# A change to a kernel

A Trainium2 kernel in raw Bass. Each change is traced through the code before it is run; then its result is given, and at the end why.

## The inputs

From the reference program:

~~~python
D_MODEL = 1024
BATCH = 1
SEQ = 1024
DEPTH = 2
N_HEADS = 8
HEAD_DIM = 64
ATT_WIDTH = N_HEADS * HEAD_DIM
POOL_GROUPS = 4
POOL_WIDTH = D_MODEL - ATT_WIDTH
POOL_GROUP_DIM = POOL_WIDTH // POOL_GROUPS
POOL_WINDOWS = (2, 4, 8, 16)
MIX_WIDTH = ATT_WIDTH + POOL_WIDTH
IN_WIDTH = 3 * ATT_WIDTH + POOL_WIDTH
DILATED_BRANCHES = ((128, 1), (512, 4), (2048, 16))
ROT_DIM = HEAD_DIM // 4
ROPE_THETA = 500000.0
N_EXPERT_GROUPS = 4
EXPERTS_PER_GROUP = 4
N_EXPERTS = N_EXPERT_GROUPS * EXPERTS_PER_GROUP
TOP_K_IN_GROUP = 2
D_EXPERT = D_MODEL // 4
RMS_EPS = 1e-6
NEG_INF = -1e30
kernel_name = "hybrid_dilated_attn_pool_hiermoe"
_drawn_inputs = setup_inputs
def setup_inputs(seed: int = 0) -> dict:
    key = jax.random.key(seed)
    ks = jax.random.split(key, 16)
    f32 = jnp.float32
    nrm = lambda k, shape: jax.random.normal(k, shape, dtype=f32)
    return {
        "x": nrm(ks[0], (BATCH, SEQ, D_MODEL)),
        "norm1_gain": 1.0 + 0.02 * nrm(ks[1], (DEPTH, D_MODEL)),
        "w_in": nrm(ks[2], (DEPTH, D_MODEL, IN_WIDTH)) * D_MODEL ** -0.5,
        "q_norm_gain": 1.0 + 0.02 * nrm(ks[3], (DEPTH, HEAD_DIM)),
        "k_norm_gain": 1.0 + 0.02 * nrm(ks[4], (DEPTH, HEAD_DIM)),
        "w_pool": nrm(ks[5], (DEPTH, POOL_GROUPS, POOL_GROUP_DIM, POOL_GROUP_DIM)) * POOL_GROUP_DIM ** -0.5,
        "pool_scale": 1.0 + 0.02 * nrm(ks[6], (DEPTH, POOL_WIDTH)),
        "w_out": nrm(ks[7], (DEPTH, MIX_WIDTH, D_MODEL)) * MIX_WIDTH ** -0.5,
        "norm2_gain": 1.0 + 0.02 * nrm(ks[8], (DEPTH, D_MODEL)),
        "w_group": nrm(ks[9], (DEPTH, D_MODEL, N_EXPERT_GROUPS)) * D_MODEL ** -0.5,
        "b_group": 0.01 * nrm(ks[10], (DEPTH, N_EXPERT_GROUPS)),
        "w_router": nrm(ks[11], (DEPTH, D_MODEL, N_EXPERTS)) * D_MODEL ** -0.5,
        "b_router": 0.01 * nrm(ks[12], (DEPTH, N_EXPERTS)),
        "w_gate": nrm(ks[13], (DEPTH, N_EXPERTS, D_MODEL, D_EXPERT)) * D_MODEL ** -0.5,
        "w_up": nrm(ks[14], (DEPTH, N_EXPERTS, D_MODEL, D_EXPERT)) * D_MODEL ** -0.5,
        "w_down": nrm(ks[15], (DEPTH, N_EXPERTS, D_EXPERT, D_MODEL)) * D_EXPERT ** -0.5,
    }
def setup_inputs(seed=0):
    import zlib
    import numpy as np
    out = dict(_drawn_inputs(seed))
    spreads = {}
    factors = {'q_norm_gain': 6.743, 'k_norm_gain': 8.0, 'b_group': 2.873, 'b_router': 4.261}
    for name, (base, spread) in spreads.items():
        noise = np.random.default_rng([zlib.crc32(name.encode()), seed]).standard_normal(out[name].shape)
        drawn = base * np.exp(spread * noise) if base else spread * noise
        out[name] = __import__('jax').numpy.asarray(drawn.astype(out[name].dtype))
    for name, factor in factors.items():
        out[name] = (out[name] * factor).astype(out[name].dtype)
    return out
~~~

## The kernel

This version passes the check below. Parts that the changes do not touch are left out, as marked.

~~~python
import math
from contextlib import ExitStack
import numpy as np
import concourse.bass as bass
from concourse import mybir
P = 128
DEPTH, SEQ, D = 2, 1024, 1024
HEADS, HD = 8, 64
ATT = HEADS * HD
NG, GD = 4, 128
POOL_WINDOWS = (2, 4, 8, 16)
BRANCHES = ((128, 1), (512, 4), (2048, 16))
ROT, THETA = HD // 4, 500000.0
EG, EPG = 4, 4
NE, FE = EG * EPG, 256
EPS = 1e-6
NEG = -1e30
T = SEQ // P
K = D // P
PAIRS = HEADS // 2
BLOCKS = (2 * SEQ - NE) // P + NE
ROWS = BLOCKS * P
NR = EG + NE
C_MASK, C_ID, C_LOW, C_ONE = 0, SEQ, SEQ + P, SEQ + 2 * P
# ... lines 25 to 35 left out
G1, G2, PSC = 0, K, 2 * K
ROWS_A = HEADS * T
GQK = 2 * K + NG
BIAS_R = GQK + 2 * HD
NPAR = BIAS_R + NR
# ... lines 41 to 43 left out
OUT_ROWS = SEQ + ROWS
BIAS = BLOCKS
def shape_constants():
    c = np.zeros((P, C_ALL), np.float32)
    row = np.arange(P)[:, None]
    dist = (T - 1) * P + row - np.arange(SEQ)[None, :]
# ... lines 50 to 52 left out
    c[:, C_MASK:C_MASK + SEQ] = np.where(count > 0, np.log(np.maximum(count, 1)), NEG)
# ... lines 54 to 57 left out
    ang = np.arange(SEQ, dtype=np.float32)[:, None] * inv_freq.astype(np.float32)[None, :]
# ... lines 59 to 69 left out
    c[:, C_SPARE:C_SPARE + 32] = SEQ + 1 + P * np.minimum(np.arange(32), BLOCKS - 1)[None, :] + row
# ... lines 71 to 73 left out
def trunk(nc, x, norm1_gain, w_in, q_norm_gain, k_norm_gain, w_pool, pool_scale, w_out,
# ... lines 75 to 80 left out
    with ctx:
# ... lines 82 to 86 left out
        token_rows = nc.dram_tensor("token_rows", (SEQ, D), f32, kind="Internal").ap()
        xr_start = -(-nc.sbuf_base // 32) * 32
        xr = sb("x_res", [P, T, D])
        PAD = 16
        AT_V = 4 * K * 512
        AT_U = AT_V + T * ATT
        AT_K = AT_U + NG * (PAD + SEQ)
        AT_Q = AT_K + 4 * SEQ
        big_start = -(-nc.sbuf_base // 32) * 32
        big = sb("big", [P, AT_Q + 4 * SEQ])
# ... lines 97 to 100 left out
        uT = big[:, AT_U:AT_K].rearrange("p (g s) -> p g s", g=NG)
        kT_r = big[:, AT_K:AT_Q]
        qT_r = big[:, AT_Q:AT_Q + 4 * SEQ]
# ... lines 104 to 109 left out
        par = sb("par", [P, NPAR])
        wr_all = sb("wr_all", [P, DEPTH * K * NR + P])
        wpool = sb("wpool", [P, NG, GD])
        st = sb("st", [P, 160])
        gate_w = sb("gate_w", [P, 2, T])
        row_tok = sb("row_tok", [P, 32], i32)
        block_e = sb("block_e", [P, 32], i32)
        start_i = sb("start_i", [P, NE + 1], i32)
# ... lines 118 to 124 stand in the diff
        list_bits = A[:, 7744:7840].bitcast(i32).rearrange("p (k b) -> p k b", k=3)
        list_gate = A[:, 7840:7872]
        row_dst = A[:, 7872:7904].bitcast(i32)
        raw_in = [u_flat.rearrange("p (k n) -> p k n", k=K), W[:, 3, :, :], kT_r.rearrange("p (k n) -> p k n", k=K),
                  u_flat.rearrange("p (k n) -> p k n", k=K)]
        w_in_hi = [part(f"w_in_hi{i}", 2 * i * K * 512, K * 512) for i in range(2)]
# ... lines 131 to 139 left out
        assert AT_E + SLOTS * E_ALL <= AT_Q + 4 * SEQ
# ... lines 141 to 153 left out
        u_nat = A[:, 7168:7680].rearrange("p (g c) -> p g c", g=NG)
        H1 = 3 * SEQ
        AT_H1 = 4 * K * 512 - H1
        q_parts = [part("q_parts0", AT_A, SEQ), part("q_parts1", AT_H1, SEQ)]
        k_high = [part("k_high0", AT_A + 4096, SEQ), part("k_high1", AT_H1 + SEQ, SEQ)]
        k_low = [part("k_low0", AT_A + 5120, SEQ), part("k_low1", AT_H1 + 2 * SEQ, SEQ)]
        att = kT_r.rearrange("p (a t c) -> p a t c", a=PAIRS, c=P)
        prT = ring(2048, SEQ, inner=P)
        pr = [A[:, at:at + SEQ] for at in (1024, 6144, 7168)]
        xs2 = ring(2048, D)
        h2T = ring(4096, D, inner=P)
        in_row = [A[:, 6144:6656].bitcast(f16).rearrange("p (t r) -> p t r", r=P),
                  wpool[:, :, :].rearrange("p g c -> p (g c)").bitcast(f16).rearrange("p (t r) -> p t r", r=P)]
# ... lines 167 to 205 left out
        pooled = sem("pooled")
# ... lines 207 to 210 left out
        s_done = sem("s_done")
# ... lines 212 to 221 left out
        pm_done = sem("pm_done")
        poolT_ready = sem("poolT_ready")
# ... lines 224 to 257 left out
        gu_split = sem("gu_split")
# ... lines 259 to 264 left out
        dn_done = sem("dn_done")
# ... lines 266 to 269 left out
        s_passed = sem("s_passed")
        def upto(l, per_layer, n):
            return l * per_layer + n + BIAS
# ... lines 273 to 280 left out
        s_wpool = sem("s_wpool")
# ... lines 282 to 313 left out
        def block_steps(eng, used, body, maybe, skip):
# ... lines 315 to 319 left out
            def group(t, m, n):
                with eng.If(used > t):
# ... lines 322 to 342 left out
        SURE = (2 * SEQ // P - 1) // RING
        SPARE = BLOCKS - 2 * SEQ // P
# ... lines 345 to 357 left out
        for name, n in (("lg", T * NR), ("M", T * NE), ("Ms", T * NE), ("OH", 2 * T * NE), ("rank", NR), ("goh", EG),
                        ("rel", 2 * T), ("rb", 2 * T), ("row", 4), ("pick", 4 * NE), ("ge", T * EG), ("ee", T * EG),
                        ("gm", T), ("gs", T), ("pt", T), ("dm", T), ("e2", T), ("rd", T), ("m12", 2 * T),
                        ("te", NE), ("start", NE), ("blk", 2 * T)):
# ... lines 362 to 369 left out
        def R(name, inner=None):
            return places[name].rearrange("p (a b) -> p a b", b=inner) if inner else places[name]
        ROW_PARAMS = ((norm1_gain, G1, K), (norm2_gain, G2, K), (pool_scale, PSC, NG))
        block = ctx.enter_context(nc.Block())
        @block.sync
        def _(sp):
# ... lines 376 to 380 left out
            def load_in(l, i, c):
                win = w_in[ds(l, 1), :, :].rearrange("a (k p) n -> p (a k) n", p=P)
                for g in range(2):
                    k = slice(g * K // 2, (g + 1) * K // 2)
                    sp.dma_start(raw_in[i][:, k, :], win[:, k, c * 512:(c + 1) * 512]).then_inc(s_win[i][g], 16)
# ... lines 386 to 388 left out
            load_in(0, 1, 2)
            sp.dma_start(cst[:, C_ID + P:C_ALL], consts[:, C_ID + P:C_ALL]).then_inc(s_cst, 16)
            for l in range(DEPTH):
                for src, at, n in ((q_norm_gain, GQK, HD), (k_norm_gain, GQK + HD, HD), (b_group, BIAS_R, EG),
                                   (b_router, BIAS_R + EG, NE)):
                    sp.dma_start(par_all[:, l, at:at + n], src[l, :].partition_broadcast(P)).then_inc(s_par, 16)
            sp.wait_ge(s_ms, 2)
            with sp.Fori(0, DEPTH) as l:
# ... lines 397 to 410 stand in the diff
                    for i in range(RING):
                        sp.wait_ge(s_xg[i], l * (16 * USES[i]))
                        sp.sem_inc(s_passed, 1)
                    for t in range(2, 2 + RING):
                        sp.dma_start(xr[:, t, :], out[t * P:(t + 1) * P, :]).then_inc(s_again[t], 16)
                    for t in range(2, 2 + RING):
# ... lines 417 to 419 left out
                    sp.sem_inc(s_passed, 1)
# ... lines 421 to 425 left out
                sp.wait_ge(pm_done, upto(l, 2 * NG, 0))
                sp.sem_inc(s_passed, 1)
                sp.wait_ge(gates_listed, upto(l, 1, 0))
                sp.sem_inc(s_passed, 1)
                sp.dma_start(wpool[:, :, :], w_pool[ds(l, 1), :, :, :].rearrange("a g c e -> c (a g) e"))\
                    .then_inc(s_wpool, 16)
                sp.wait_ge(rows_t, 1)
                sp.wait_ge(x_ready, upto(l, T, T))
                load_in(l, 2, 1)
                sp.wait_ge(win_split, upto(l, 8, 2))
                load_in(l, 3, 3)
# ... lines 437 to 449 left out
                    sp.dma_start(w_dn[slot],
                                 w_down.rearrange("l e (k p) f -> p (l e) k f", p=P)[:, ds(l * NE + e, 1), :, :]
                                 .rearrange("p a k f -> p (a k) f")).then_inc(s_dn[slot], 16)
                def report_gu(e):
                    sp.wait_ge(s_gu[slot_of(e)], l * (32 * (NE // SLOTS)) + 32 * (e // SLOTS + 1))
                    sp.sem_inc(gu_loaded, 1)
# ... lines 456 to 462 stand in the diff
                    load_gu(e)
                    load_dn(e)
                report_gu(0)
                report_dn(0)
                sp.wait_ge(op_done, upto(l, T, T))
                for e in range(2, SLOTS):
# ... lines 469 to 474 left out
                sp.sem_inc(s_passed, 1)
                for e in range(SLOTS, NE + 2):
                    if e < NE:
                        ended = sp.value_load(start_i[0:1, e - SLOTS + 1:e - SLOTS + 2], min_val=0, max_val=BLOCKS)
                        sp.wait_ge(gu_split, upto(l, 2 * BLOCKS, 2 * ended))
                        sp.sem_inc(s_passed, 1)
# ... lines 481 to 484 left out
                    if d >= SLOTS:
                        ended = sp.value_load(start_i[0:1, d - SLOTS + 1:d - SLOTS + 2], min_val=0, max_val=BLOCKS)
                        sp.wait_ge(dn_done, upto(l, BLOCKS, ended))
                        sp.sem_inc(s_passed, 1)
# ... lines 489 to 492 left out
                with sp.If(l < DEPTH - 1):
                    ended = sp.value_load(start_i[0:1, NE - 3:NE - 2], min_val=0, max_val=BLOCKS)
                    sp.wait_ge(dn_done, upto(l, BLOCKS, ended))
                    load_in((l + 1) % DEPTH, 0, 0)
        @block.gpsimd
        def _(pool):
# ... lines 499 to 502 left out
            for s in (x_ready, pooled, wo_split):
# ... lines 504 to 521 left out
            with pool.Fori(0, DEPTH) as l:
                ch.restart()
                pool.wait_ge(t_evac, upto(l, 3 * T, 3 * T))
                sA = W[:, 2, :, :].rearrange("p k n -> p (k n)")[:, 0:PAD + SEQ]
                sB = W[:, 2, :, :].rearrange("p k n -> p (k n)")[:, 1280:1280 + PAD + SEQ]
                pool.wait_ge(z_done, upto(l, 4 * T, 4 * T))
                pool.sem_inc(s_passed, 1)
                nc.gpsimd.memset(sA[:, 0:PAD], 0.0)
                nc.gpsimd.memset(uT[:, :, 0:PAD], 0.0)
                ch.link(nc.gpsimd.memset(sB[:, 0:PAD], 0.0))
                def pool_group(g):
                    win = POOL_WINDOWS[g]
                    u = uT[:, g, :]
                    src, step, bufs = u, 1, [sA, sB]
                    while step < win:
                        dst = bufs[0]
                        bufs.reverse()
                        ch.link(nc.gpsimd.tensor_tensor(out=dst[:, PAD:], in0=src[:, PAD:],
                                                        in1=src[:, PAD - step:PAD + SEQ - step], op=ALU.add))
# ... lines 541 to 543 left out
                    ch.link(nc.gpsimd.tensor_tensor(out=src[:, PAD:PAD + n], in0=src[:, PAD:PAD + n],
                                                    in1=cst[:, C_INV:C_INV + n], op=ALU.mult))
                    ch.link(nc.gpsimd.tensor_scalar(src[:, PAD + n:], src[:, PAD + n:], 1.0 / win, None, ALU.mult))
                    ins = nc.gpsimd.tensor_tensor(out=u[:, PAD:], in0=src[:, PAD:], in1=u[:, PAD:],
                                                  op=ALU.subtract)
                    ins.then_inc(pooled, 1)
                    pool.wait_ge(pooled, upto(l, NG, g + 1))
                    pool.sem_inc(s_passed, 1)
                for g in range(NG):
# ... lines 553 to 561 left out
                for h in range(2):
                    pool.wait_ge(s_wout[h], (l + 1) * 16)
                    pool.sem_inc(s_passed, 1)
                split_out(0, 0, K * 512).then_inc(wo_split, 1)
                split_out(1, 0, K * 512 - H1)
                pool.wait_ge(s_done, upto(l, 16 * PAIRS, 16 * PAIRS))
                pool.sem_inc(s_passed, 1)
                split_out(1, K * 512 - H1, K * 512).then_inc(wo_split, 1)
                pool.wait_ge(rows_known, upto(l, 1, 1))
                for i in range(2):
                    pool.wait_ge(s_tok[i], (l + 1) * (16 * (T // 2)) + 1)
                    pool.sem_inc(s_passed, 1)
                def load_rows(j, slot, m):
                    if not first(j):
                        pool.wait_ge(xtm_done, upto(l, BLOCKS, j - RING + 1))
                        pool.wait_ge(s_xg[slot], l * (16 * USES[slot]) + 16 * m)
                        pool.sem_inc(s_passed, 1)
                    pool.indirect_dma_start(
                        out=xg[slot], out_offset=None, in_=token_rows,
                        in_offset=bass.IndirectOffsetOnAxis(ap=row_tok[:, j:j + 1], axis=0),
                        bounds_check=SEQ - 1, oob_is_err=False).then_inc(s_xg[slot], 16)
                def add_rows(j):
                    pool.wait_ge(may_add, j + 1)
                    pool.wait_ge(y0_ready, upto(l, BLOCKS, j + 1))
                    pool.sem_inc(s_passed, 1)
                    pool.wait_ge(y1_ready, upto(l, BLOCKS, j + 1))
                    pool.sem_inc(s_passed, 1)
# ... lines 589 to 592 left out
                pool.sem_inc(s_passed, 1)
# ... lines 594 to 600 left out
                pool.sem_inc(s_passed, 1)
# ... lines 602 to 604 left out
        def _(a_):
# ... lines 606 to 630 left out
            def first_gain(l):
                sc.activation(par[:, G1:G1 + K], par_flat[:, ds(l * NPAR + G1, K)], ACT.Copy).then_inc(gain_in, 1)
# ... lines 633 to 642 left out
            with a_.Fori(0, DEPTH) as l:
                ch.restart()
                a_.wait_ge(x_ready, upto(l, T, 1))
                sc.activation(par[:, K:NPAR], par_flat[:, ds(l * NPAR + K, NPAR - K)], ACT.Copy).then_inc(params, 1)
                def evac_turned(h, t, n):
                    at = tile_of(h * T + t) * P
                    dst, bank = ((qT[:, :, at:at + P], 6), (kT[:, :, at:at + P], 6),
                                 (uT[:, :, PAD + at:PAD + at + P], 7))[n]
# ... lines 651 to 654 left out
                def q_top(p, a):
                    own, other = heads(a)
                    sc.activation(q_parts[a][own, :], qT[own, p, :], ACT.Copy).then_inc(q_high_in, 1)
                def k_top(p, a, c=slice(0, SEQ)):
                    own, other = heads(a)
                    sc.activation(k_high[a][own, c], kT[own, p, c], ACT.Copy).then_inc(k_high_in, 1)
                def k_other(p, a):
                    own, other = heads(a)
                    sc.activation(k_high[a][other, :], kT[own, p, :], ACT.Copy).then_inc(k_copied, 1)
                def in_act(t, par_, h):
# ... lines 665 to 684 left out
                    if h and last(t, T):
                        a_.wait_ge(t_evac, upto(l, 3 * T, 3 * T - 2))
                        k_top(0, 0, slice(P, SEQ))
# ... lines 688 to 705 left out
                def exp(m):
                    i, b = m % T, m % 2
                    nk = (i + 1) * P
                    a_.wait_ge(sm_ready, upto(l, ROWS_A, m + 1))
# ... lines 710 to 712 left out
                def att_evac(p):
                    for h in range(2):
                        a_.wait_ge(at_done, upto(l, 2 * PAIRS, p * 2 + h + 1))
                        sc.activation(attT[:, p, h * 512:(h + 1) * 512], ps[:, 4 + h, :], ACT.Copy).then_inc(at_ev, 1)
                exp(0)
                for m in range(ROWS_A):
# ... lines 719 to 722 left out
                    a_.wait_ge(pt0_done, upto(l, ROWS_A, m + 1))
                    if m >= 2:
                        a_.wait_ge(pv_done, upto(l, ROWS_A, m - 1))
# ... lines 726 to 729 left out
                    if n == 0:
                        a_.wait_ge(s_done, upto(l, ROWS_A, p * 16))
# ... lines 732 to 736 left out
                    if p < PAIRS - 1:
                        if n == 10:
                            k_other(p + 1, 0)
                        if n == 8:
                            a_.wait_ge(s_done, upto(l, ROWS_A, p * 16 + 8))
# ... lines 742 to 750 left out
                def cat_high(t, par_):
# ... lines 752 to 754 left out
                    sc.activation(cat_hi[par_][:, 4:8, :], poolT[:, :, ds(t * P, P)], ACT.Copy).then_inc(cat_top, 1)
                a_.wait_ge(at_ev, upto(l, 2 * PAIRS, 2 * PAIRS))
                a_.wait_ge(pv_done, upto(l, 16 * PAIRS, 16 * PAIRS))
                a_.wait_ge(poolT_ready, upto(l, 2 * NG, 2 * NG))
# ... lines 759 to 779 left out
                def moe_down(t, slot, m):
                    a_.wait_ge(dn_done, upto(l, BLOCKS, t + 1))
                    if not first(t):
                        a_.wait_ge(s_add, upto_added(l, t))
                        a_.sem_inc(s_passed, 1)
# ... lines 785 to 807 left out
                def maybe_down(t, slot, m):
                    with a_.If(used > t):
                        a_.wait_ge(silu_done, upto(l, BLOCKS, t + 1))
                        a_.wait_ge(aT_ready, upto(l, BLOCKS, t + 1))
                        if not last(t, BLOCKS):
                            a_.wait_ge(gu_split, upto(l, 2 * BLOCKS, 2 * t + (4 if near_end(t, BLOCKS) else 5)))
# ... lines 814 to 816 left out
                        a_.sem_inc(s_passed, 1)
# ... lines 818 to 822 left out
                def maybe_act(t, slot, m):
                    with a_.If(used > t):
# ... lines 825 to 840 left out
                a_.sem_inc(s_passed, 1)
                used = a_.value_load(start_i[0:1, NE:NE + 1], min_val=2 * SEQ // P, max_val=BLOCKS)
                e1 = expert_of(1)
                for i in range(2):
                    a_.wait_ge(s_tok[i], (l + 1) * (16 * (T // 2)) + 1)
                    a_.sem_inc(s_passed, 1)
                a_.wait_ge(s_base, (l + 1) * (16 * T))
                a_.sem_inc(s_passed, 1)
# ... lines 849 to 859 left out
                block_steps(a_, used, moe_act, maybe_act, skip_act)
# ... lines 861 to 872 left out
        def _(dve):
            ve = nc.vector
            ch = Chain(dve, s_dve)
            for s in (staged, win_split, r_ready, hT_ready, var_ready, zqk_free, qk_ready, sm_ready, pt1_ev, o_ev,
                      poolT_ready, cat_ready, x_upd, xs2_ready, h2T_ready, logits, ge_ready, dm_ready, chosen, placed, located, rows_known, routed,
                      xgT_ready, a_ready, y0_ready, gate_parts, gu_split):
                dve.sem_inc(s, BIAS)
            ch.link(ve.memset(wr_all[:, DEPTH * K * NR:], 0.0))
            def rsqrt(ss, sd, r, tmp, scale):
                ch.link(ve.tensor_scalar(tmp, ss, scale, EPS, ALU.mult, ALU.add))
                ch.link(ve.reciprocal(r, sd))
                ch.link(ve.tensor_tensor(out=tmp, in0=tmp, in1=r, op=ALU.mult))
                ch.link(ve.tensor_tensor(out=tmp, in0=tmp, in1=r, op=ALU.mult))
                ch.link(ve.tensor_scalar(tmp, tmp, -0.5, 1.5, ALU.mult, ALU.add))
                ch.link(ve.tensor_tensor(out=r, in0=tmp, in1=r, op=ALU.mult))
            def times_gain(dst, gain, banks, waited):
                for h in range(2):
                    ins = ve.tensor_tensor(out=dst[:, 4 * h:4 * h + 4, :],
                                           in0=ps[:, banks + h, :].rearrange("p (a c) -> p a c", c=P),
                                           in1=spread(gain[:, 4 * h:4 * h + 4], P), op=ALU.mult)
# ... lines 893 to 897 left out
            def gain1(l, n):
                dve.wait_ge(xt_done, upto(l, TURNS, turns_to(n)))
                hi, lo = hT_hi[tile_of(n) % 2], hT_lo[tile_of(n) % 2]
                for h in range(2):
                    ins = ve.tensor_tensor(out=hi[:, 4 * h:4 * h + 4, :],
                                           in0=ps[:, h, :].rearrange("p (a c) -> p a c", c=P),
                                           in1=spread(par[:, G1 + 4 * h:G1 + 4 * h + 4], P), op=ALU.mult)
                ch.link(ins)
                for k in range(K):
                    ins = ve.scalar_tensor_tensor(out=lo[:, k, :], in0=ps[:, k // 4, (k % 4) * P:(k % 4 + 1) * P],
                                                  scalar=par[:, G1 + k:G1 + k + 1], in1=hi[:, k, :].bitcast(f32),
                                                  op0=ALU.mult, op1=ALU.subtract)
# ... lines 910 to 917 left out
            def first_q_low(l):
                dve.wait_ge(q_high_in, upto(l, 2 * PAIRS, 1))
                ve.tensor_tensor(out=q_parts[0][HD:P, :], in0=qT[0:HD, 0, :],
# ... lines 921 to 936 left out
            def norm_qk(l, t, par_, h):
# ... lines 938 to 940 left out
                ch.link(ve.tensor_scalar(st[:, 16:24], st[:, 16:24], 1.0 / HD, EPS, ALU.mult, ALU.add))
# ... lines 942 to 946 left out
                ch.link(ve.tensor_tensor(out=tmp, in0=var, in1=r, op=ALU.mult))
                ch.link(ve.tensor_tensor(out=tmp, in0=tmp, in1=r, op=ALU.mult))
                ch.link(ve.tensor_scalar(tmp, tmp, -0.5 * scale, 1.5 * scale, ALU.mult, ALU.add))
                ch.link(ve.scalar_tensor_tensor(out=r, in0=tmp, scalar=st[:, 128 + tile_of(n):129 + tile_of(n)], in1=r,
                                                op0=ALU.mult, op1=ALU.mult))
# ... lines 952 to 956 left out
                ve.tensor_tensor(out=z, in0=ps[:, 2 + 2 * par_, :].rearrange("p (h c) -> p h c", c=HD),
                                 in1=spread(r, HD), op=ALU.mult).then_inc(zqk_free, 1)
                dve.wait_ge(zqk_free, upto(l, 2 * T, n + 1))
                g = par[:, GQK + HD * h:GQK + HD * (h + 1)].unsqueeze(1).to_broadcast([P, HEADS, HD])
                ch.link(ve.tensor_tensor(out=z, in0=z, in1=g, op=ALU.mult))
# ... lines 962 to 964 left out
                ve.tensor_tensor(out=rope[:, 0, :, :], in0=z[:, :, 0:ROT], in1=table(C_COS, 0, ROT), op=ALU.mult)
                ve.tensor_tensor(out=rope[:, 1, :, 0:half], in0=z[:, :, half:ROT], in1=table(C_SIN, 0, half), op=ALU.mult)
                ch.link(ve.tensor_tensor(out=rope[:, 1, :, half:ROT], in0=z[:, :, 0:half],
                                         in1=table(C_SIN, half, half), op=ALU.mult))
# ... lines 969 to 980 left out
            with dve.Fori(0, DEPTH) as l:
# ... lines 982 to 984 left out
                def k_lower(p, a, n, c=slice(0, SEQ)):
                    own = slice(HD * a, HD * (a + 1))
                    dve.wait_ge(k_high_in, upto(l, 2 * PAIRS + 1, n))
                    return ve.tensor_tensor(out=k_low[a][own, c], in0=kT[own, p, c],
                                            in1=k_high[a][own, c].bitcast(f32), op=ALU.subtract)
                def first_copy(c):
                    return ve.tensor_copy(k_high[0][HD:P, c], kT[0:HD, 0, c])
                def q_low(p, a, n):
                    own, other = slice(HD * a, HD * (a + 1)), slice(HD * (1 - a), HD * (2 - a))
                    dve.wait_ge(q_high_in, upto(l, 2 * PAIRS, n + 1))
                    ve.tensor_tensor(out=q_parts[a][other, :], in0=qT[own, p, :],
                                     in1=q_parts[a][own, :].bitcast(f32), op=ALU.subtract)
                for n, c in enumerate((slice(P, SEQ), slice(0, P))):
# ... lines 998 to 1003 left out
                def mask(m):
                    n, i, b = m % 16, m % T, m % 2
                    nk = (i + 1) * P
                    if m >= 3:
# ... lines 1008 to 1010 left out
                        else:
                            dve.wait_ge(pt0_done, upto(l, ROWS_A, j + 1))
                    dve.wait_ge(s_done, upto(l, ROWS_A, m + 1))
                    dve.sem_inc(s_passed, 1)
                    ve.tensor_tensor_reduce(
                        out=pr[m % 3][:, 0:nk], in0=ps[:, 2 * b:2 * b + 2, :].rearrange("p a c -> p (a c)")[:, 0:nk],
                        in1=cst[:, C_MASK + SEQ - nk:C_MASK + SEQ], scale=-1.0, scalar=3.0e38, op0=ALU.add,
                        op1=ALU.min, accum_out=st[:, 64 + n:65 + n]).then_inc(sm_ready, 1)
                def half_evac(m):
                    i, b = m % T, m % 2
                    dve.wait_ge(pt1_done, upto(l, 8 * PAIRS, 4 * (m // T) + i - 3))
                    if m >= 2:
                        dve.wait_ge(pv_done, upto(l, ROWS_A, m - 1))
                    ve.tensor_copy(prT[b][:, 4:i + 1, :], ps[:, 5, 0:(i - 3) * P]
                                   .rearrange("p (a c) -> p a c", c=P)).then_inc(pt1_ev, 1)
                def over_sum(hd):
                    p, a = hd // 2, hd % 2
                    den, r = st[:, 80 + T * a:80 + T * (a + 1)], st[:, 112 + T * a:112 + T * (a + 1)]
                    dve.wait_ge(p_ready, upto(l, ROWS_A, T * hd + T))
                    ch.link(ve.reciprocal(r, den))
                    dve.wait_ge(pv_done, upto(l, ROWS_A, T * hd + T))
# ... lines 1032 to 1037 stand in the diff
                for m in range(ROWS_A):
                    p, n = m // 16, m % 16
                    if m + 2 < ROWS_A:
                        mask(m + 2)
                    if m % T >= 4:
# ... lines 1043 to 1048 stand in the diff
                            q_low(q, a, 2 * q + a)
# ... lines 1050 to 1060 stand in the diff
                    if 0 < t < T - 1:
                        dve.wait_ge(ranked, upto(l, T, t))
                    ve.scalar_tensor_tensor(out=R("lg", NR)[:, ds(t, 1), :],
                                            in0=ps[:, 6 + par_, 0:NR].unsqueeze(1),
                                            scalar=st[:, 8 + par_:9 + par_] if last(t, T) else 1.0,
                                            in1=par[:, BIAS_R:BIAS_R + NR].unsqueeze(1), op0=ALU.mult,
                                            op1=ALU.add).then_inc(logits, 1)
                def gain2(t, par_):
                    dve.wait_ge(xt2_done, upto(l, T, t + 1))
                    if last(t, T):
                        times_gain(h2T[par_], par[:, G2:G2 + K], 4, h2T_ready)
                    else:
                        ve.tensor_copy(h2T[par_], ps[:, 4:6, :].rearrange("p a (k n) -> p (a k) n", n=P)).then_inc(h2T_ready, 1)
                def cat_low(t, par_):
                    dve.wait_ge(cat_top, upto(l, T, t + 1))
                    for c, src in ((0, attT), (4, poolT)):
# ... lines 1077 to 1087 left out
                def choose(t):
# ... lines 1089 to 1095 left out
                    tt(R("beats", 32), R("beats", 32),
                       cst[:, C_BEATS:C_BEATS + 32].unsqueeze(1).to_broadcast([P, NR // 4, 32]), ALU.mult)
# ... lines 1098 to 1101 left out
                    ve.scalar_tensor_tensor(out=R("M", NE)[:, t, :].rearrange("p (g e) -> p g e", e=EPG), in0=places,
                                            scalar=2.0, in1=group, op0=ALU.is_lt, op1=ALU.mult).then_inc(chosen, 1)
                    for k in range(2):
                        ins = ve.scalar_tensor_tensor(out=OH[:, t, k, :].rearrange("p (g e) -> p g e", e=EPG), in0=places,
                                                      scalar=float(k), in1=group, op0=ALU.is_equal, op1=ALU.mult)
# ... lines 1107 to 1114 left out
                def place(a, b):
# ... lines 1116 to 1119 left out
                    tt(pick, OH[:, a:b, :, :], ranks.unsqueeze(2).to_broadcast([P, n, 2, NE]), ALU.mult)
# ... lines 1121 to 1127 left out
                    ch.link(ve.scalar_tensor_tensor(out=row, in0=rb[:, a:b, :], scalar=-float(P), in1=rel[:, a:b, :],
                                                    op0=ALU.mult, op1=ALU.add))
# ... lines 1130 to 1134 left out
                def out_dve(t, par_, m):
# ... lines 1136 to 1155 left out
                    ve.scalar_tensor_tensor(out=xs2[par_], in0=xr[:, t, :], scalar=r, in1=gain2_row,
                                            op0=ALU.mult, op1=ALU.mult).then_inc(xs2_ready, 1)
# ... lines 1158 to 1168 left out
                ch.link(ve.tensor_reduce(R("te"), big, AX.X, ALU.add))
                big = R("tmp")[:, 0:NE * NE].rearrange("p (e f) -> p e f", f=NE)
                tt(big, R("te").unsqueeze(1).to_broadcast([P, NE, NE]),
                   cst[:, C_LT:C_LT + NE * NE].rearrange("p (e f) -> p e f", f=NE), ALU.mult)
# ... lines 1173 to 1175 left out
                tt(big, OH, R("start").unsqueeze(1).unsqueeze(1).to_broadcast([P, T, 2, NE]), ALU.mult)
# ... lines 1177 to 1180 left out
                ve.tensor_tensor(out=in_block, in0=R("tmp2", 32), in1=spread(cst[:, C_TOK:C_TOK + 2 * T], 32),
                                 op=ALU.mult).then_inc(located, 1)
# ... lines 1183 to 1187 left out
                ch.link(ve.tensor_scalar(R("spare"), ps[:, 2, 0:32], 0.0, float(2 * SEQ), ALU.is_equal, ALU.mult))
# ... lines 1189 to 1191 left out
                ch.link(ve.tensor_tensor(out=start_i[:, NE:NE + 1], in0=R("start")[:, NE - 1:NE],
                                         in1=R("te")[:, NE - 1:NE], op=ALU.add))
# ... lines 1194 to 1200 left out
                dve.sem_inc(s_passed, 1)
                picked = R("picked").rearrange("p (t k e) -> p t k e", k=2, e=NE)
                tt(picked, OH, el.unsqueeze(2).to_broadcast([P, T, 2, NE]), ALU.mult)
# ... lines 1204 to 1207 left out
                tt(R("spare"), R("spare"), cst[:, C_SPARE:C_SPARE + 32], ALU.mult)
                ch.link(ve.scalar_tensor_tensor(out=row_dst[:, :], in0=ps[:, 2, 0:32], scalar=-1.0, in1=R("spare"),
                                                op0=ALU.add, op1=ALU.add))
                def gu_low(raw, t, slot, h):
                    dve.wait_ge(gu_top, upto(l, 2 * BLOCKS, 2 * t + h + 1))
                    i = (2 * slot + h) % 3
                    ve.tensor_tensor(out=gu_lo[i], in0=raw, in1=gu_hi[i].bitcast(f32), op=ALU.subtract)\
                        .then_inc(gu_split, 1)
# ... lines 1216 to 1229 left out
                tt(gate_w[:, 0, :], R("rd"), R("pt"), ALU.mult)
                tt(gate_w[:, 1, :], gate_w[:, 0, :], R("e2"), ALU.mult)
                rows_evac(0)
                dve.wait_ge(s_base, (l + 1) * (16 * T))
                dve.sem_inc(s_passed, 1)
# ... lines 1235 to 1241 left out
                for k in range(3):
                    ins = ve.tensor_tensor(out=in_gate[:, :, k, :], in0=R("tmp3", 32), in1=spread(parts[:, k, :], 32),
                                           op=ALU.mult)
                ins.then_inc(gate_parts, 1)
                used = dve.value_load(start_i[0:1, NE:NE + 1], min_val=2 * SEQ // P, max_val=BLOCKS)
                def y_evac(t, slot, m):
                    dve.wait_ge(dn_done, upto(l, BLOCKS, t + 1))
# ... lines 1249 to 1258 left out
                def moe_dve(t, slot, m):
# ... lines 1260 to 1268 left out
                    ve.scalar_tensor_tensor(out=act, in0=ps[:, 2, FE:2 * FE], scalar=list_gate[:, ds(t, 1)], in1=sg,
                                            op0=ALU.mult, op1=ALU.mult).then_inc(a_ready, 1)
# ... lines 1271 to 1278 left out
                def maybe_evac(t, slot, m):
                    with dve.If(used > t):
# ... lines 1281 to 1285 left out
                        dve.sem_inc(s_passed, 1)
                    with dve.Else():
                        dve.sem_inc(y0_ready, 1)
                def maybe_dve(t, slot, m):
                    with dve.If(used > t):
                        moe_dve(t, slot, m)
                    with dve.Else():
                        maybe_evac(t - 1, *before(slot, m))
                        if not last(t, BLOCKS):
                            dve.sem_inc(xgT_ready, 1)
                            dve.sem_inc(gu_split, 1 if near_end(t, BLOCKS) else 2)
                        dve.sem_inc(a_ready, 1)
                def skip_dve(t, m, n):
                    maybe_evac(t - 1, 0, m)
                    dve.sem_inc(xgT_ready, rows_ahead(t, n))
                    dve.sem_inc(gu_split, halves_ahead(t, n))
                    dve.sem_inc(a_ready, n)
                    dve.sem_inc(y0_ready, n - 1)
                block_steps(dve, used, moe_dve, maybe_dve, skip_dve)
# ... lines 1305 to 1318 left out
        def _(pe):
            te = nc.tensor
            for s in (xt_done, z_done, tqk_done, s_done, pt0_done, pt1_done, pv_done, at_done, pm_done,
                      op_done, xt2_done, rt_done, ranked, counted, listed, gates_listed, xtm_done, gu_done, gu_half, a_t_done, dn_done):
# ... lines 1323 to 1325 left out
            te.transpose(ps[:, 7, 0:DEPTH * GQK], par_rows, ident[0:DEPTH * GQK, 0:DEPTH * GQK]).then_inc(rows_t, 1)
            def transposes(bank, srcs):
                for i, src in enumerate(srcs):
                    ins = te.transpose(ps[:, bank + i // 4, (i % 4) * P:(i % 4 + 1) * P], src, ident)
# ... lines 1330 to 1332 left out
            with pe.Fori(0, DEPTH) as l:
# ... lines 1334 to 1337 left out
                def z(par_, i, split, turned):
                    hi = w_in_hi[i].rearrange("p (k n) -> p k n", k=K)
                    lo = w_in_lo[i].rearrange("p (k n) -> p k n", k=K)
                    for k in range(K):
                        if split is not None and k % (K // 2) == 0:
                            pe.wait_ge(win_split, upto(l, 8, 2 * split + k // (K // 2) + 1))
                        for n, (a, b) in enumerate(((hT_hi, hi), (hT_hi, lo), (hT_lo, hi))):
                            ins = te.matmul(ps[:, 2 + 2 * par_ + i, :], a[turned][:, k, :], b[:, k, :],
# ... lines 1346 to 1352 left out
                def turn_u(t):
                    pe.wait_ge(u_copied, upto(l, T, t + 1))
                    transposes(7, [u_nat[:, g, :] for g in range(NG)]).then_inc(tqk_done, 1)
# ... lines 1356 to 1387 left out
                pe.sem_inc(s_passed, 1)
                def scores(m):
# ... lines 1390 to 1394 left out
                    if m >= 2:
                        pe.wait_ge(sm_ready, upto(l, ROWS_A, m - 1))
                    nk = (i + 1) * P
                    for c in range(0, nk, 512):
                        w = min(512, -(-(nk - c) // 256) * 256)
                        te.matmul(ps[:, 2 * b + c // 512, 0:w], q_parts[a][:, i * P:(i + 1) * P],
                                  k_high[a][:, c:c + w], start=True, stop=False)
                        ins = te.matmul(ps[:, 2 * b + c // 512, 0:w], q_parts[a][:, i * P:(i + 1) * P],
                                        k_low[a][:, c:c + w], start=False, stop=True)
                    ins.then_inc(s_done, 1)
                def probs_t(m):
                    i, b = m % T, m % 2
                    pe.wait_ge(p_ready, upto(l, ROWS_A, m + 1))
                    pe.wait_ge(pt0_ev, upto(l, ROWS_A, m))
# ... lines 1409 to 1413 left out
                def probs_v(m):
                    hd, i, b = m // T, m % T, m % 2
                    pe.wait_ge(pt0_ev, upto(l, ROWS_A, m + 1))
# ... lines 1417 to 1420 left out
                    for j in range(i + 1):
                        ins = te.matmul(ps[:, 6 + hd % 2, i * HD:(i + 1) * HD], prT[b][:, j, :],
                                        v[:, j, hd * HD:(hd + 1) * HD], start=j == 0, stop=j == i)
                    ins.then_inc(pv_done, 1)
                def att_t(p):
                    pe.wait_ge(o_ev, upto(l, HEADS, 2 * p + 2))
                    pe.wait_ge(pt0_ev, upto(l, ROWS_A, min(16 * p + 20, ROWS_A)))
# ... lines 1428 to 1437 stand in the diff
                    probs_t(m)
                    if m >= 16 and m % 16 == 3:
# ... lines 1440 to 1455 stand in the diff
                    hi = w_o_hi[h].rearrange("p (k n) -> p k n", k=K)
                    lo = w_o_lo[h].rearrange("p (k n) -> p k n", k=K)
                    for k in ks:
                        for n, (a, b) in enumerate(((cat_hi, hi), (cat_hi, lo), (cat_lo, hi))):
                            ins = te.matmul(ps[:, 2 * par_ + h, :], a[par_][:, k, :], b[:, k, :],
                                            start=k == 0 and n == 0, stop=k == K - 1 and n == 2)
                    return ins
                def rank(t):
                    pe.wait_ge(chosen, upto(l, T, t + 1))
                    out_ = ps[:, rank_bank(t), P + t * NE:P + (t + 1) * NE]
                    ins = te.matmul(out_, low, R("M", NE)[:, t, :], start=True, stop=t == 0)
                    if t:
                        ins = te.matmul(out_, ones, R("Ms", NE)[:, t, :], start=False, stop=True)
# ... lines 1469 to 1477 left out
                def router(t, par_):
                    pe.wait_ge(h2T_ready, upto(l, T, t + 1))
                    for k in range(K):
                        ins = te.matmul(ps[:, 6 + par_, 0:P], h2T[par_][:, k, :],
# ... lines 1482 to 1520 left out
                te.matmul(ps[:, 1, 0:NE], ones, R("Ms", NE)[:, T - 1, :], start=True, stop=False)
                te.matmul(ps[:, 1, 0:NE], ones, R("M", NE)[:, T - 1, :], start=False, stop=True).then_inc(counted, 1)
                rank(T - 1)
                pe.wait_ge(located, upto(l, 1, 1))
                for c in range(2 * T):
                    ins = te.matmul(ps[:, 2, 0:32], in_row[c // T][:, c % T, :], in_block[:, c, :],
# ... lines 1527 to 1539 left out
                def gate_up(t, slot):
                    for k in range(K):
                        h = k // (K // 2)
                        if k % (K // 2) == 0:
                            pe.wait_ge(gu_split, upto(l, 2 * BLOCKS, 2 * t + h + 1))
                        c = slice(k % (K // 2) * 2 * FE, (k % (K // 2) + 1) * 2 * FE)
                        hi, lo = gu_hi[(2 * slot + h) % 3][:, c], gu_lo[(2 * slot + h) % 3][:, c]
                        for n, (a, b) in enumerate(((xgT_hi, hi), (xgT_hi, lo), (xgT_lo, hi))):
                            ins = te.matmul(ps[:, 2, :], a[:, k, :], b, start=k == 0 and n == 0,
# ... lines 1549 to 1552 left out
                def down(t):
# ... lines 1554 to 1557 left out
                    pe.sem_inc(s_passed, 1)
                    at = weights(t)
                    for h in range(2):
                        for k in range(2):
                            ins = te.matmul(ps[:, 4 + h, :], aT[:, k, :], big[:, ds(at + (E_GU + k * D + 512 * h), 512)],
                                            start=k == 0, stop=k == 1)
                    ins.then_inc(dn_done, 1)
                xtm(0, 0, 0)
                used = pe.value_load(start_i[0:1, NE:NE + 1], min_val=2 * SEQ // P, max_val=BLOCKS)
                def list_gates():
                    pe.wait_ge(gate_parts, upto(l, 1, 1))
                    for c in range(2 * T):
                        ins = te.matmul(ps[:, 7, 0:96], in_row[c // T][:, c % T, :],
# ... lines 1571 to 1573 left out
                def moe_pe(t, slot, m):
# ... lines 1575 to 1577 left out
                    pe.sem_inc(s_passed, 1)
# ... lines 1579 to 1587 left out
                def maybe_down(t):
                    with pe.If(used > t):
# ... lines 1590 to 1592 left out
                        pe.wait_ge(dn_done, upto(l, BLOCKS, t + 1))
                        pe.sem_inc(s_passed, 1)
                    with pe.Else():
                        pe.sem_inc(dn_done, 1)
                def maybe_pe(t, slot, m):
                    with pe.If(used > t):
# ... lines 1599 to 1607 left out
                def skip_pe(t, m, n):
# ... lines 1609 to 1614 left out
                    pe.sem_inc(dn_done, n - 1)
                block_steps(pe, used, moe_pe, maybe_pe, skip_pe)
# ... lines 1617 to 1619 left out
def kernel(**inputs):
# ... lines 1621 to 1630 left out
    return r.results[0]["out_x"][:SEQ].reshape(1, SEQ, D)
~~~

## The check

Each version is built for the chip and then run in the instruction-level simulator with its race detector on. The run must end, and the outputs must be finite and agree with the reference within bounds. A version can fail by a data race, a semaphore race, a deadlock, NaN or inf, wrong values, a read of memory that it has not written, or a refusal by the build. The simulator fills memory that was never written with NaN and refuses most reads of bytes that still belong to an earlier tile.

## Change 1, to the kernel above

~~~diff
--- before.py
+++ after.py
@@ -118,7 +118,7 @@
         ps = ctx.enter_context(nc.psum_tensor("ps", [P, 8, 512], f32))
         qT = qT_r[:, :].rearrange("p (a s) -> p a s", a=PAIRS)
         kT = kT_r[:, :].rearrange("p (a s) -> p a s", a=PAIRS)
-        attT, poolT = qT, kT
+        attT, poolT = qT, uT[:, :, PAD:PAD + SEQ]
         v = v_r[:, :].rearrange("p (t c) -> p t c", t=T)
         u_flat = big[:, AT_U:AT_U + K * 512]
         gate_bits = A[:, 7680:7680 + 6 * T].bitcast(i32).rearrange("p (k c) -> p k c", k=3)
@@ -397,14 +397,15 @@
                 wout = w_out[ds(l, 1), :, :].rearrange("a (k p) n -> p (a k) n", p=P)
                 with sp.If(l > 0):
                     used = sp.value_load(start_i[0:1, NE:NE + 1], min_val=2 * SEQ // P, max_val=BLOCKS)
+                    sp.wait_ge(dn_done, upto(l, BLOCKS, used - BLOCKS))
+                    sp.wait_ge(gu_split, upto(l, 2 * BLOCKS, 0))
+                    sp.sem_inc(s_passed, 1)
+                    load_in(l, 1, 2)
                     sp.wait_ge(s_add, upto_added(0, used))
                     sp.sem_inc(s_passed, 1)
                     for t in range(2):
                         sp.dma_start(xr[:, t, :], out[t * P:(t + 1) * P, :]).then_inc(s_again[t], 16)
                     sp.sem_inc(spare_may, 1)
-                    sp.wait_ge(dn_done, upto(l, BLOCKS, used - BLOCKS))
-                    sp.wait_ge(gu_split, upto(l, 2 * BLOCKS, 0))
-                    load_in(l, 1, 2)
                     for t in range(2):
                         sp.wait_ge(s_again[t], l * 16)
                         sp.sem_inc(x_ready, 1)
@@ -456,7 +457,7 @@
                 def report_dn(e):
                     sp.wait_ge(s_dn[slot_of(e)], l * (16 * (NE // SLOTS)) + 16 * (e // SLOTS + 1))
                     sp.sem_inc(dn_loaded, 1)
-                sp.wait_ge(pm_done, upto(l, 2 * NG, 2 * NG))
+                sp.wait_ge(s_done, upto(l, ROWS_A, ROWS_A))
                 sp.dma_start(gain2_row, norm2_gain[ds(l, 1), :].to_broadcast([P, D])).then_inc(s_gain2, 16)
                 sp.wait_ge(cat_ready, upto(l, T, T))
                 for e in range(2):
@@ -1032,6 +1033,11 @@
                     ve.tensor_tensor(out=att[:, p, :, HD * a:HD * (a + 1)],
                                      in0=ps[:, 6 + a, :].rearrange("p (t c) -> p t c", c=HD),
                                      in1=spread(r, HD), op=ALU.mult).then_inc(o_ev, 1)
+                def mixed(n):
+                    g, h = n // 2, n % 2
+                    dve.wait_ge(pm_done, upto(l, 2 * NG, n + 1))
+                    ve.tensor_scalar(poolT[:, g, 512 * h:512 * h + 512], ps[:, 2 * h + 1, :],
+                                     par[:, PSC + g:PSC + g + 1], None, ALU.mult).then_inc(poolT_ready, 1)
                 ch.restart()
                 mask(0)
                 mask(1)
@@ -1043,6 +1049,8 @@
                         half_evac(m)
                     if m >= T and m % T == 1:
                         over_sum(m // T - 1)
+                    if 3 <= m // T < 7 and m % T < 2:
+                        mixed(2 * (m // T - 3) + m % T)
                     a, q = 1 - n // T, p + n // T
                     if q < PAIRS:
                         if n % T == 1:
@@ -1050,11 +1058,6 @@
                         if n % T == 2:
                             k_lower(q, a, 2 * q + a + 2).then_inc(staged, 1)
                 over_sum(HEADS - 1)
-                for n in range(2 * NG):
-                    g, h = n // 2, n % 2
-                    dve.wait_ge(pm_done, upto(l, 2 * NG, n + 1))
-                    ve.tensor_scalar(poolT[:, g, 512 * h:512 * h + 512], ps[:, n % 4, :],
-                                         par[:, PSC + g:PSC + g + 1], None, ALU.mult).then_inc(poolT_ready, 1)
                 ch.restart()
                 def add_bias(t, par_):
                     dve.wait_ge(rt_done, upto(l, T, t + 1))
@@ -1428,10 +1431,19 @@
                     pe.wait_ge(pt1_ev, upto(l, 8 * PAIRS, 8 * p + 8))
                     for h in range(2):
                         transposes(4 + h, [att[:, p, 4 * h + i, :] for i in range(4)]).then_inc(at_done, 1)
+                def mix(n):
+                    g, h = n // 2, n % 2
+                    if n == 0:
+                        pe.wait_ge(s_wpool, (l + 1) * 16)
+                        pe.wait_ge(pooled, upto(l, NG, NG))
+                    te.matmul(ps[:, 2 * h + 1, :], wpool[:, g, :], uT[:, g, PAD + 512 * h:PAD + 512 * h + 512],
+                              start=True, stop=True).then_inc(pm_done, 1)
                 scores(0)
                 scores(1)
                 for m in range(ROWS_A):
                     if m + 2 < ROWS_A:
+                        if 3 <= (m + 2) // T < 7 and (m + 2) % T in (4, 5):
+                            pe.wait_ge(poolT_ready, upto(l, 2 * NG, 2 * ((m + 2) // T - 3) + m % T - 1))
                         scores(m + 2)
                     if m >= 20 and m % 16 == 4:
                         pe.wait_ge(at_ev, upto(l, 2 * PAIRS, m // 16 * 2))
@@ -1440,16 +1452,10 @@
                         att_t(m // 16 - 1)
                     if m >= 1:
                         probs_v(m - 1)
+                    if 3 <= m // T < 7 and m % T < 2:
+                        mix(2 * (m // T - 3) + m % T)
                 probs_v(ROWS_A - 1)
                 att_t(PAIRS - 1)
-                pe.wait_ge(s_wpool, (l + 1) * 16)
-                pe.wait_ge(pooled, upto(l, NG, NG))
-                for n in range(2 * NG):
-                    g, h = n // 2, n % 2
-                    if n >= 4:
-                        pe.wait_ge(poolT_ready, upto(l, 2 * NG, n - 3))
-                    te.matmul(ps[:, n % 4, :], wpool[:, g, :], uT[:, g, PAD + 512 * h:PAD + 512 * h + 512],
-                                  start=True, stop=True).then_inc(pm_done, 1)
                 pe.wait_ge(poolT_ready, upto(l, 2 * NG, 2 * NG))
                 pe.wait_ge(at_ev, upto(l, 2 * PAIRS, 2 * PAIRS))
                 def project(par_, h, ks=range(K)):
~~~

### Trace

1. The diff, hunk by hunk.
- Setup: `poolT` moves from `kT` to `uT[:, :, PAD:PAD + SEQ]`.
- SP, `l > 0`: the `dn_done` and `gu_split` waits and `load_in(l, 1, 2)` move ahead of the `s_add` wait. One `s_passed` increment is added.
- SP, `gain2_row`: its load waits for `s_done` at 64 instead of `pm_done` at 8.
- DVE: `mixed(n)` reads bank `2 * h + 1`, writes `poolT` and runs at m = 24, 25, 32, 33, 40, 41, 48, 49. The trailing loop is removed.
- PE: `mix(n)` writes bank 1 or 3 at the same m, and `scores` gains a `poolT_ready` wait. The trailing loop with its `s_wpool`, `pooled` and `poolT_ready` waits is removed.

2. Are banks 1 and 3 free when `mix` writes them? `scores(m)` uses bank `2 * b + c // 512`, so banks 1 and 3 are touched only for i >= 4. At PE m=24, bank 1 was last filled by scores(22), i=6, and read by mask(22). In that same trip scores(26) has already waited for `sm_ready` at `m - 1` = 25, so masks 0 to 24 are done. At m=25, bank 3 was last used by scores(23), and scores(27) waits for 26 masks. At m=49, scores(51) waits for 50, which covers mask(47). The `sm_ready` wait closes reuse on entry.

3. Do the next scores overwrite a product before it is read? Bank 1 is next written by scores(28), issued at m=26. The new wait is 2*(3-3)+2-1 = 1, which is mixed(0). scores(29), at m=27, waits for 2, which is mixed(1). For head 4, scores(36) waits for 3 and scores(37) for 4. For head 6, scores(52) waits for 7 and scores(53) for 8. Each count matches its bank. scores(26) and scores(27) have nk of 384 and 512, so they stay in banks 0 and 2. Masks with i < 4 read no second bank either.

4. Can DVE and PE block each other? DVE at m=24 runs mask(26), which needs scores(26), issued by PE before mix(0). It then holds at `pm_done` 1. Before mix(0), PE runs probs_t(24), needing `p_ready` 25 and so mask(24), done in DVE trip 22. It also runs probs_v(23), needing half_evac(23) from DVE trip 23. Neither needs DVE work after mixed(0). At m=25, mask(27) needs scores(27), over_sum(2) needs probs_v(23), and mixed(1) needs mix(1), which follows probs_v(24). `o_ev` for bank 7 came from over_sum(1) at trip 17. `q_low` and `k_lower` follow at n % T of 1 and 2, well before the next head's scores at m % T = 6. At m=48 and 49 the pattern repeats with n = 6 and 7, a total of 8. The waits advance without a cycle in the printed lines.

5. Are the operands of mix(0) present? It waits for `s_wpool` at `(l + 1) * 16` and `pooled` at NG. SP issues the `wpool` load before `load_in(l, 2, 1)`, hence before attention. Pool reaches `pooled` through `z_done` and `t_evac`, before its own `s_done` wait. The body of its `for g` loop is not printed; `pool_group` itself waits on nothing in attention. Later mixes follow on the same in-order queue.

6. Does writing `poolT` in place spoil an input? mixed(0) writes uT group 0, columns PAD to PAD+511, exactly what mix(0) read; `pm_done` 1 proves that read finished. mix(1) reads columns PAD+512 onward, and mix(2) reads group 1. No half is read twice. Pool's accesses to all groups ended before mix(0). The scale `par[:, PSC + g...]` is the operand used before, and the PSUM source with SBUF destination is legal for VectorE.

7. Who else writes uT while `poolT` lives? `raw_in[3]` loads there before the projection of u. `raw_in[0]` for the next layer waits for a late `dn_done`. AT_U is 20480 and `big` ends at 32832, so expert slots may cover it. Their first loads follow `sp.wait_ge(cat_ready, upto(l, T, T))`, and `cat_low` waits for `cat_top`, the ACT read. Thus both readers are finished. The places of `cat_hi` and `cat_lo` are not printed. ACT waits for `pv_done` at 64 before using them, which fits the 4096 columns of `v`, not uT.

8. What did the removed loop also order? `poolT_ready` 8 used to follow every mask and over_sum(7); it now arrives around m=49. `project` writes banks 0 to 3. PE has passed `p_ready` 64 in probs_t(63), hence mask(63). Banks 6 and 7: att_t(3) waits for `o_ev` 8, so over_sum(7) has read bank 7. Bank 5: the `pt1_ev` wait at 32 covers half_evac. ACT waits for `at_ev` 8, which follows `o_ev`. `att` in kT no longer competes with `poolT`. Each old implication still has a line.

9. Is the earlier `load_in(l, 1, 2)` safe? It fills W[:,3], columns 12288 to 16383. The wait `used - BLOCKS` gives all used downs of layer l-1, and `gu_split` gives all splits. The y tiles are written after the last `dn_done` and read by the adds until `s_add`; were they in W[:,3], this would race. Their places are not printed. The load's own waits name only the weight consumers, and nothing printed puts y there. `row_dst` and `list_gate` are in A, as is `u_nat`, which is live while all of W holds w_in; A therefore likely does not overlap W[:,3].

10. Is the `gain2_row` load safe at `s_done` 64? That proves `q_parts`, `k_high` and `k_low` have been read, but not `pr[0]` (mask(63), exp(63), probs_t(63)) nor `prT`. Its place is not printed. A[:, 0:1024] is named for `q_parts0` if `AT_A` is A's start, and would fit the new wait; A[:, 1024:2048] is `pr[0]` and would race. No printed line decides between them.

11. Weighing. The visible bank schedule, counts and in-place writes all close. The riskiest new access is mix(n) into banks 1 and 3, closed by the `sm_ready` wait on entry and the new `poolT_ready` wait on exit. What remains is a possible race at the unprinted places of `gain2_row` or the y tiles. The forecast is a pass.

Verdict before the run: it passes the check (chance of passing: 77 in 100).

### Result

The version passed the check. It also gave the right result on a Trainium2 chip.

## Why change 1 passed

A near version failed with a data race:

~~~text
RaceCondition: Single-core race (core 0)
WRITE(big) without proper synchronization with prior op READ(big) which is DVE instruction #981, but this WRITE is only synchronized with DVE instructions through #980. The current op is SDMA packets on HWDGE queue of SP (qSPDynamicHW) engines 0,1,2,3,4,5,6,7,8,9,10,11,12,13,14,15 (#75 on engine 0).
Prior Instruction I-6605 : DVE TensorTensor out=[dt.float32r@gu_lo1_77_set:[[2048, 128], [1, 2048]]] in=[dt.float32@big_set:R[DVE_tmp_6616][[32832, 128], [1, 2048]], dt.float32@gu_hi1_74_set:[[2048, 128], [1, 2048]]] op=AluOpType.subtract  update:S[gu_split]++1
[cut]
~~~

From that version to this one:

~~~diff
--- before.py
+++ after.py
@@ -399,4 +399,5 @@
                     used = sp.value_load(start_i[0:1, NE:NE + 1], min_val=2 * SEQ // P, max_val=BLOCKS)
                     sp.wait_ge(dn_done, upto(l, BLOCKS, used - BLOCKS))
+                    sp.wait_ge(gu_split, upto(l, 2 * BLOCKS, 0))
                     sp.sem_inc(s_passed, 1)
                     load_in(l, 1, 2)
~~~

The easiest place to break is SP's early `load_in(l, 1, 2)`, which overwrites `raw_in[1]`, that is `W[:, 3, :, :]` in `big`, after layer 0's experts. With BLOCKS = 31, the `dn_done` wait at l = 1 comes to 31 + `used`, all used downs of layer 0. A down proves the splits that its own block needed, but not every split. DVE also splits gate/up halves ahead: `maybe_dve` still adds to `gu_split` in its `Else`, and `maybe_down` on ACT waits for `2 * t + (4 if near_end(t, BLOCKS) else 5)`. A half read for a block that never runs may have no down behind it. `sp.wait_ge(gu_split, upto(l, 2 * BLOCKS, 0))` comes to 62 + 31 = 93, every layer-0 split, skipped ones included.

The near version lacks only that line. Its message shows an SP DMA write of `big`, synchronised with DVE through #980, while DVE #981 still reads `big`: the `gu_low` subtract that increments `gu_split`. The message does not print the DMA's source line; `load_in(l, 1, 2)` is likely. That #981 was a look-ahead split is likely too.

The rule comes from the code and the message: the waits before the load must cover the last reader. The kernel before the change had the same `gu_split` wait in front of this load.

The trace in hindsight. Step 9 decided it: "`gu_split` gives all splits" names the closing wait, but does not say why `dn_done` alone falls short, and step 11 ranks the PSUM banks as the riskiest access instead. The recounts hold: `poolT_ready` 1, 2, 3, 4, 7, 8 for scores(28), (29), (36), (37), (52), (53); AT_U 20480; `big` 32832 columns. Steps 7, 9 and 10 lean on unprinted places: `cat_hi`, `cat_lo`, the y tiles, `gain2_row`, and in step 9 the inference that A lies outside `W[:,3]`. The pass settles the `gain2_row` and y-tile doubts for the simulator's race detector; the right result on the chip does not by itself prove an order.

To carry over. When a load into reused memory is moved earlier, list every reader of those bytes, including work done ahead for blocks that may be skipped, and check that the waits before the load cover each reader's completion.
